# A change to a kernel

A Trainium2 kernel in Tile. Each change is traced through the code before it is run; then its result is given, and at the end why.

## The inputs

From the reference program:

~~~python
D_MODEL = 1024
BATCH = 1
SEQ = 512
DEPTH = 1
GRID_W = 64
CTX_LEN = 256
MIX_W = D_MODEL
GDN_W = MIX_W // 2
GDN_DK = 128
GDN_DV = 128
GDN_HEADS = GDN_W // GDN_DV
SSM_W = MIX_W - GDN_W
SSM_HEADDIM = 64
SSM_HEADS = SSM_W // SSM_HEADDIM
SSM_GROUPS = 2
SSM_STATE = 128
SHORT_CONV = 3
CHUNK = 64
D_FF = ((8 * D_MODEL // 3 + 127) // 128) * 128
FFN_CONV = 3
EPS = 1e-6
GDN_SPLITS = (GDN_HEADS * GDN_DK, GDN_HEADS * GDN_DK, GDN_HEADS * GDN_DV, GDN_W, 2 * GDN_HEADS, 2 * GDN_HEADS)
SSM_SPLITS = (SSM_W, SSM_W, SSM_GROUPS * SSM_STATE, SSM_GROUPS * SSM_STATE, 2 * SSM_HEADS)
IN_DIM = sum(GDN_SPLITS) + sum(SSM_SPLITS)
GDN_CONV_CH = 2 * GDN_HEADS * GDN_DK + GDN_HEADS * GDN_DV
SSM_CONV_CH = SSM_W + 2 * SSM_GROUPS * SSM_STATE
DEPTH_2 = 2
Q_BLOCK = 128
N_A = DEPTH_2 // 2
N_B = DEPTH_2 - N_A
ALPHA = (2.0 * DEPTH_2) ** 0.25
BETA = (8.0 * DEPTH_2) ** -0.25
A_HEAD_DIM = 64
A_HEADS = D_MODEL // A_HEAD_DIM
LORA_W = 64
LORA_A = 64
LORA_G = 128
def setup_inputs(seed=0):
    out = dict(first_inputs(seed))
    for name, value in second_inputs(seed + 1).items():
        if name != "x":
            out[name + "_2"] = value
    return out
def setup_inputs(seed=0):
    import zlib
    import numpy as np
    out = dict(_drawn_inputs(seed))
    spreads = {}
    factors = {'ctx': 3.745,
     'c_ctx': 5.155,
     'b_ada': 3.844,
     'norm1_g': 2.746,
     'gdn_norm_g': 6.624,
     'ssm_conv_b': 7.277,
     'ssm_D': 35.432,
     'ssm_norm_g': 4.793,
     'norm2_g': 3.63,
     'ffn_conv_b': 8.0,
     'a_w1_2': 8.0,
     'a_w2_2': 8.0,
     'a_a0_2': 7.003,
     'a_k_k_2': 19.452,
     'a_k_a_2': 5.488,
     'a_lnx_g_2': 5.904,
     'a_lnx_b_2': 8.0,
     'b_subln_g_2': 5.179}
    for name, (base, spread) in spreads.items():
        noise = np.random.default_rng([zlib.crc32(name.encode()), seed]).standard_normal(out[name].shape)
        drawn = base * np.exp(spread * noise) if base else spread * noise
        out[name] = jnp.asarray(drawn.astype(out[name].dtype))
    for name, factor in factors.items():
        out[name] = (out[name] * factor).astype(out[name].dtype)
    return out
~~~

## The kernel

This version passes the check below. Parts that the changes do not touch are left out, as marked.

~~~python
import math
from contextlib import contextmanager
import numpy as np
import concourse.bass as bass
from concourse import mybir
F32 = mybir.dt.float32
F32R = mybir.dt.float32r
AF = mybir.ActivationFunctionType
ALU = mybir.AluOpType
AX = mybir.AxisListType
PSUM = bass.MemoryType.PSUM
DRAM = bass.MemoryType.DRAM
# ... lines 13 to 75 left out
def _pack(i):
# ... lines 77 to 98 left out
    a["w_ada"] = _wt(i["w_ada"][0])
# ... lines 100 to 115 left out
    vec = {
        "rowp": rowp, "c": _cm(i["c"][0]), "cc": _cm(i["c_ctx"]), "b_ada": _cm(i["b_ada"][0]),
# ... lines 118 to 132 left out
def weave(*streams):
    done, parked = {}, []
    heap = [(0.0, i, g) for i, g in enumerate(streams)]
    while heap:
        heap.sort(key=lambda e: e[:2])
        t, i, g = heap.pop(0)
        try:
            y = next(g)
        except StopIteration:
            continue
        if isinstance(y, str):
            done[y] = t
            heap.append((t, i, g))
# ... lines 146 to 148 left out
        elif isinstance(y, tuple):
            if all(n in done for n in y):
                heap.append((max([t] + [done[n] for n in y]), i, g))
            else:
                parked.append((t, i, g, y))
        else:
            heap.append((t + y, i, g))
    assert not parked, [e[3] for e in parked]
def schedule(cost, *streams):
# ... lines 158 to 161 left out
    while live or parked:
# ... lines 163 to 171 left out
        before = dict(cost)
        try:
            y = next(g)
# ... lines 175 to 180 left out
        if isinstance(y, str):
            done.add(y)
            live.append((end, i, g))
        elif isinstance(y, tuple):
            parked.append((end, i, g, lambda y=y: all(n in done for n in y)))
        elif callable(y):
            parked.append((end, i, g, y))
        elif y is not None:
            live.append((end + y, i, g))
class Net:
    PERM = {"x": 8, "acc": 1, "s1": 1, "wr": 2, "wl": 2, "wh": 2, "small": 6, "vn": 4, "st": 10,
# ... lines 192 to 199 left out
    def phase(self, banks=None, **bufs):
        self.n += 1
        kw = {"bufs": 1, "reuse_waits": "tile"}
        with self.tc.tile_pool(name=f"phase{self.n}", **kw) as p:
            self.pools.append((p, bufs))
            if banks:
                assert sum(banks.values()) <= 8
                with self.tc.tile_pool(name=f"banks{self.n}", space=PSUM, **kw) as self.ps:
                    self.banks = banks
                    yield
            else:
                yield
            self.pools.pop()
    def tile(self, tag, shape=(128, L), dt=F32):
        self.n += 1
        pool, bufs = next((p, b[tag]) for p, b in reversed(self.pools) if tag in b)
        return pool.tile(list(shape), dt, tag=tag, name=f"{tag}_{self.n}", bufs=bufs)
    def keep(self, name, shape, dt=F32):
        self.n += 1
        return self.pk.tile(list(shape), dt, tag=name, name=f"{name}_{self.n}", bufs=1)
    def scratch(self, name, shape, bufs=1):
        self.n += 1
        return self.pd.tile(list(shape), F32, tag=name, name=f"{name}_{self.n}", bufs=bufs)
    def bank(self, tag="mm"):
        self.n += 1
        return self.ps.tile([128, 512], F32, tag=tag, name=f"{tag}_{self.n}", bufs=self.banks[tag])
    def C(self, k, lo=0, hi=None):
        o, w = self.coff[k]
        return self.cst[:, o + lo:o + (w if hi is None else hi)]
    def V(self, k, lo=0, n=None):
        o, w = self.voff[k]
        return self.vec[:, o + lo:o + (w if n is None else lo + n)]
    def show(self, name, ap):
        if name in self.dbg:
            self.nc.sync.dma_start(self.dbg[name], ap)
# ... lines 235 to 239 left out
    def mm(self, out, l, r, **kw):
        full = l.dtype == F32R and r.shape[-1] >= 256
        self.spend("pe", out, 0.0, 2400.0 if full else 600.0 if l.shape[-1] > 64 else 790.0)
        self.last_mm = self.nc.tensor.matmul(out, l, r, **kw).ins
# ... lines 244 to 255 left out
    def tt(self, out, a, b, op):
        self.spend("dve", out, 0.06, 960.0)
        self.nc.vector.tensor_tensor(out, a, b, op=op)
# ... lines 259 to 269 left out
    def unit(self, src, kt=8, tags=("wh", "wl")):
# ... lines 271 to 287 left out
    def mm3(self, ps, wh, wl, ah, al, first, last):
        mm = self.mm
        mm(ps, wh, ah, start=first, stop=False)
        mm(ps, wh, al, start=False, stop=False)
        mm(ps, wl, ah, start=False, stop=last)
    def gemm(self, ps, w, acts, kt=8):
# ... lines 294 to 296 left out
    def acts_of(self, k):
        if k == len(self.acts):
            self.acts.append((self.tile("a", dt=F32R), self.tile("a", dt=F32R)))
# ... lines 300 to 304 left out
    def last_gemms(self, srcs, acts, add, stats, prepare, tags, following=()):
        self.acts, us, kt = [], [], len(acts)
        for i, t in enumerate(TOKENS):
            for m in range(8):
                if i == 0:
                    us.append(self.unit(srcs[m], kt, tags[m]))
# ... lines 311 to 318 left out
    def first_gemms(self, srcs, prepare, ready, banks=None):
        us = self.units + [self.unit(w, tags=("wh", "wl") if i < 2 else ("wx", "wx"))
                           for i, w in enumerate(srcs) if i >= len(self.units)]
        self.units = []
        ps = [self.bank(b) for b in banks or ["mm"] * len(srcs)]
# ... lines 324 to 342 left out
    def add_square(self, acc, x, first, n=L):
        if first:
            self.act(acc, x, AF.Square)
        else:
            s = self.tile("se", (128, n))
            self.act(s, x, AF.Square)
            self.tt(acc, acc, s, ALU.add)
    def rstd_of(self, acc, n=L):
        ps = self.bank("l2")[:, :n]
        self.mm(ps, self.C("ones"), acc, start=True, stop=True)
        r = self.tile("lt", (128, n))
        self.act(r, ps, AF.Ln, scale=1.0 / 1024, bias=self.C("val", 0, 1))
        self.act(r, r, AF.Exp, scale=-0.5)
        return r
    def rms_stats(self, t):
        ps, acc = self.bank("l2")[:, t], self.acc[:, t]
        self.mm(ps, self.C("ones"), acc, start=True, stop=True)
        self.act(acc, ps, AF.Ln, scale=1.0 / 1024, bias=self.C("val", 0, 1))
# ... lines 361 to 363 left out
        if m == 0 and t.start == 0:
            self.acc = self.tile("acc")
        self.add_square(self.acc[:, t], x, m == 0, 256)
    def silu_gate(self, out, x, n=L):
        e = self.tile("se", (128, n))
        self.act(e, x, AF.Exp, scale=-1.0)
        self.sigmoid_tail(e)
        self.tt(out, x, e, ALU.mult)
    def sigmoid_tail(self, e):
        self.ts(e, e, 1.0, ALU.add, 1e19, ALU.min)
        self.act(e, e, AF.Ln)
        self.act(e, e, AF.Exp, scale=-1.0)
    def run(self):
        tc, nc = self.tc, self.nc
        nc.scalar.preload_act_table_set("natural_log_exp_and_others")
        with tc.tile_pool(name="perm", bufs=1) as self.pk, \
                tc.tile_pool(name="dscratch", bufs=1, space=DRAM) as self.pd:
            self.pools = [(self.pk, self.PERM)]
            self.setup()
            for f in (self.block1, self.ffn, self.rwkv, self.mlp0, self.attention, self.mlp1):
                f()
                if self.stop == f.__name__:
                    return
    def setup(self):
        nc = self.nc
        self.vec = self.keep("vec", self.a["vec"].shape)
        nc.sync.dma_start(self.vec, self.a["vec"])
        self.cst = self.keep("cst", self.a["cst"].shape)
        nc.scalar.dma_start(self.cst, self.a["cst"])
        self.selr = self.keep("selr", [128, 64], F32R)
        self.round(self.selr, self.C("sel"))
    def conditions(self):
        e = self.tile("small", (128, 16))
        self.act(e[:, 0:8], self.V("c"), AF.Exp, scale=-1.0)
        self.act(e[:, 8:16], self.V("cc"), AF.Exp, scale=-1.0)
        self.ts(e, e, 1.0, ALU.add)
        self.recip(e, e)
        self.cs = self.keep("csilu", (128, 8, 2))
        self.tt(self.cs[:, :, 0], self.V("c"), e[:, 0:8], ALU.mult)
        self.tt(self.cs[:, :, 1], self.V("cc"), e[:, 8:16], ALU.mult)
    def norm1(self):
        nc = self.nc
        self.mod, modc = self.keep("mod", (128, 48)), self.keep("modc", (128, 16))
        gx, gc = self.tile("small", (128, 8)), self.tile("small", (128, 8))
        sc, sx = self.tile("acc", (128, LC)), self.tile("s1")
        cn, xn = [], []
        for k in range(4):
            t = self.tile("sA", (128, 2, LC))
            nc.scalar.dma_start(t, self.a["ctxT"][k * 256:(k + 1) * 256, :].rearrange("(a p) t -> p a t", p=128))
            cn += [t[:, 0], t[:, 1]]
        for k in range(KT):
            xn.append(self.tile("x"))
            nc.scalar.dma_start(xn[k], self.a["xT"][k * 128:(k + 1) * 128, :])
        for k in range(KT):
            self.add_square(sc, cn[k], k == 0, LC)
        for k in range(KT):
            self.add_square(sx, xn[k], k == 0, L)
        rc, rx = self.rstd_of(sc, LC), self.rstd_of(sx, L)
        tags = (["pq"] * 2 + ["ps", "a"]) * 8
        self.hc, self.hx = [], []
        for q in range(4):
            two = slice(2 * q, 2 * q + 2)
            ps = self.bank("pA")[:, 0:8].rearrange("p (i m t) -> p i m t", i=2, t=2)
            for m in range(2):
                for i in range(2):
                    for half in range(2):
                        w = self.tile(tags.pop(0), (128, 4, 128))
                        nc.sync.dma_start(w, self.a["w_ada"][8 * i + 2 * q + m, :, 4 * half:4 * half + 4])
                        for k in range(4):
                            self.mm(ps[:, i, m], w[:, k], self.cs[:, 4 * half + k], start=half + k == 0, stop=half + k == 4)
            for mod, g, t in ((modc, gc, 1), (self.mod, gx, 0)):
                mv = mod[:, 0:16].rearrange("p (i m) -> p i m", i=2)[:, :, two]
                self.tt(mv, ps[:, :, :, t], self.V("b_ada", 0, 16).rearrange("p (i m) -> p i m", i=2)[:, :, two], ALU.add)
                self.stt(g[:, two], mv[:, 1], 1.0, self.V("n1")[:, two], ALU.add, ALU.mult)
            for k in (2 * q, 2 * q + 1):
                t = self.tile("hc", (128, 2, LC), F32R)
                self.hc.append((t[:, 0], t[:, 1]))
                self.hx.append((self.tile("a", dt=F32R), self.tile("a", dt=F32R)))
                for v, g, r, mod, (hi, lo) in ((cn[k], gc, rc, modc, self.hc[k]), (xn[k], gx, rx, self.mod, self.hx[k])):
                    self.stt(v, v, g[:, k:k + 1], r, ALU.mult, ALU.mult)
                    self.act(hi, v, bias=mod[:, k:k + 1])
                    self.stt(lo, v, mod[:, k:k + 1], hi.bitcast(F32), ALU.add, ALU.subtract)
        self.show("hx0", self.hx[0][0].bitcast(F32))
    def ada2(self):
        ws = []
        def load(m):
            w = self.tile(("wh", "wl")[m % 2], (128, 8, 128))
            self.nc.sync.dma_start(w, self.a["w_ada"][m])
            ws.append(w)
        for m in range(16, 20):
            load(m)
        for m in range(16, 48):
            ps = self.bank("l2")[:, 0:1]
            with self.tc.issue_after(self.last_mm):
                for k in range(8):
                    self.nc.tensor.matmul(ps, ws[m - 16][:, k], self.cs[:, k, 0:1], start=k == 0, stop=k == 7)
            self.tt(self.mod[:, m:m + 1], self.V("b_ada", m, 1), ps, ALU.add)
            if m < 44:
                load(m + 4)
            yield
        self.show("mod", self.mod)
    def block1(self):
        with self.phase({"mm": 3, "l2": 2, "pA": 3}, sA=16, hc=8, pq=8, ps=6, ct=3, se=3, lt=3, AB=2, Hc=2, S=10):
            self.mixers()
            self.out_proj()
    def mixers(self):
        nc = self.nc
        self.conditions()
        self.norm1()
        self.P, self.rows, self.pair, self.G = {}, {}, {}, {}
        self.S, self.mix = {}, []
        def run(g):
            for _ in g:
                pass
        def proj(*names):
            for n in names:
                self.project(n.rstrip('0123456789'), int(n[-1]) if n[-1].isdigit() else 0)
        def gc(h):
            run(self.gdn_prep("c", (h, h + 1), "sA", "pA"))
            run(self.gdn_chain("c", (h, h + 1), "sA", "pA"))
        ada = self.ada2()
        def gx(h, tag, bk, n=0):
            i = 0
            for g in (self.gdn_prep, self.gdn_chain):
                for _ in g("x", (h,), tag, bk):
                    i += n
                    while i >= 8:
                        next(ada, None)
                        i -= 8
        def rs(w, n): run(self.row_scalars(w, n))
        def sc(): run(self.ssd_states("c", LC, None))
        def sx(): run(self.ssd_states("x", L, self.H))
        def so(): run(self.ssd_out(self.H))
        proj("small")
        rs("c", LC)
        rs("x", L)
        proj("k0", "v0", "k1", "v1")
# ... lines 501 to 515 stand in the diff
            self.gdn_gate(h)
        self.ssd_gate()
    def projections(self):
        order = [("small", 0)]
        for h in range(4):
            order += [("k", h), ("v", h)]
        order += [("xs", i) for i in range(4)] + [("B", i) for i in range(2)]
        order += [("zg", i) for i in range(4)] + [("zs", i) for i in range(4)] + [("C", 0), ("C", 1)] + [("q", i) for i in range(4)]
        for nm, i in order:
            self.project(nm, i)
            yield 5.2 if nm in ("q", "C", "zg", "zs") else 7.7
            yield f"{nm}{i}"
    def gdn_c(self):
        for h in (0, 2):
            yield ("rowsc", f"v{h + 1}")
            yield from self.gdn_prep("c", (h, h + 1), "sA", "pA")
            yield from self.gdn_chain("c", (h, h + 1), "sA", "pA")
            yield f"Sc{h}"
    def gdn_x(self, h0):
        tag, bk = (("sA", "pA"), ("a", "mm"))[h0]
        yield ("rowsx", "Sc2", "q3")
        yield 30.0 * h0
        for h in (h0, h0 + 2):
            yield from self.gdn_prep("x", (h,), tag, bk)
            yield from self.gdn_chain("x", (h,), tag, bk)
    def ssd(self):
        yield ("rowsc", "B1", "Sc0")
        yield from self.ssd_states("c", LC, None)
        yield ("rowsx", "q3", "ada2")
        yield from self.ssd_states("x", L, self.H)
        yield from self.ssd_out(self.H)
    COLS = {"small": 0, "k": 1, "v": 5, "q": 9, "xs": 13, "B": 17, "C": 19, "zg": 21, "zs": 25}
    def project(self, nm, i):
        w = self.unit(self.a["w_in"][self.COLS[nm] + i])
        for which, acts, n in (("c", self.hc, LC), ("x", self.hx, L)):
            if which == "c" and nm in ("q", "C", "zg", "zs"):
                continue
            ps = self.bank()[:, :n]
            self.gemm(ps, w, acts)
            if nm == "small":
                o = self.tile("sA", (64, n))
                self.act(o, ps[:64], AF.Identity, scale=self.C("sgn")[:64], bias=self.V("rowp", 1, 1)[:64])
            elif nm in ("zg", "zs"):
                o = self.tile("ct")
                self.silu_gate(o, ps, n)
                self.P[which, nm, i] = self.scratch("spz", (128, n), 8)
                self.nc.sync.dma_start(self.P[which, nm, i], o)
                continue
            else:
                if which == "c":
                    if i % 2 == 0:
# ... lines 567 to 573 stand in the diff
                    self.conv3(t, ps, [self.V("gcw", 12 * y + j, 1) for y in range(3)], None, n)
                else:
                    j = {"xs": 0, "B": 4, "C": 6}[nm] + i
                    self.conv3(t, ps, [self.V("scw", 8 * y + j, 1) for y in range(3)], self.V("scb", j, 1), n)
                self.silu_gate(o, t, n)
                if nm in ("q", "k"):
                    self.l2norm(o, n, 128.0 ** -0.5 if nm == "q" else 1.0)
            self.P[which, nm, i] = o
            self.show(f"{which}_{nm}{i}", o)
    def conv3(self, t, ps, w, b, n):
        if b is None:
            self.act(t, ps, AF.Copy, scale=w[1])
        else:
            self.act(t, ps, AF.Identity, scale=w[1], bias=b)
        self.stt(t[:, 1:n], ps[:, 0:n - 1], w[0], t[:, 1:n], ALU.mult, ALU.add)
        self.stt(t[:, 0:n - 1], ps[:, 1:n], w[2], t[:, 0:n - 1], ALU.mult, ALU.add)
    def l2norm(self, o, n, scale):
        t = self.tile("lt", (128, n))
        self.act(t, o, AF.Square)
        ps = self.bank("l2")[:, :n]
        self.mm(ps, self.C("ones"), t, start=True, stop=True)
        self.act(t, ps, AF.Ln, bias=self.C("val", 0, 1))
        self.act(t, t, AF.Exp, scale=-0.5)
        self.stt(o, o, scale, t, ALU.mult, ALU.mult)
    def row_scalars(self, which, n):
        nc = self.nc
        yield ("small0",)
        y = self.P[which, "small", 0]
        t, sp, val, gcum = (self.tile("sA", (64, n)) for _ in range(4))
        coef = self.tile("small", (128, 1))
        self.act(coef, self.V("rowp", 0, 1), AF.Exp)
        self.ts(coef, coef, -1.0, ALU.mult)
        self.stt(t, y, -1.0, y, ALU.mult, ALU.min)
        self.act(t, t, AF.Exp)
        self.act(t, t, AF.Ln, bias=1.0)
        self.stt(sp, y, 0.0, t, ALU.max, ALU.add)
        self.ts(val, sp, coef[:64], ALU.mult)
        self.ts(t, sp, 1e-19, ALU.max)
        self.act(t, t, AF.Ln)
        yield 5.0
        rm = self.tile("sA", (64, n))
        self.copy(rm.rearrange("p (b i) -> p b i", i=128),
                              self.C("rmask")[0:64].unsqueeze(1).to_broadcast([64, n // 128, 128]))
        nc.vector.tensor_tensor_scan(gcum[0:32], rm[0:32], val[0:32], 0.0, ALU.mult, ALU.add)
        nc.vector.tensor_tensor_scan(gcum[32:64, ::-1], rm[32:64, ::-1], val[32:64, ::-1], 0.0, ALU.mult, ALU.add)
        yield 3.0
        ra, rb = self.tile("sA", (128, n)), self.tile("sA", (128, n))
        self.copy(ra[0:64], gcum)
        self.ts(y, val, self.C("mb")[:64], ALU.mult)
        self.stt(ra[64:128], t, self.C("md")[:64], y, ALU.mult, ALU.add)
        for off, cs in ((0, 64), (64, 128)):
            for d in range(2):
                g = gcum[32 * d:32 * d + 32].rearrange("p (c i) -> p c i", i=cs)
                last = g[:, :, cs - 1:cs] if d == 0 else g[:, :, 0:1]
                o = rb[off + 32 * d:off + 32 * d + 32].rearrange("p (c i) -> p c i", i=cs)
                self.tt(o, last.to_broadcast([32, n // cs, cs]), g, ALU.subtract)
        yield 4.0
        nb = n // 128
        tk = self.tile("AB", (128, nb, 2, 128))
        for b in range(0, nb, 2):
            pst = self.bank("pA")
            for bb in (b, b + 1):
                for v, src in enumerate((ra, rb)):
                    o = ((bb - b) * 2 + v) * 128
                    self.tr(pst[:, o:o + 128], src[:, bb * 128:(bb + 1) * 128], self.C("ident"))
            self.act(tk[:, b:b + 2].rearrange("p a b c -> p (a b c)"), pst, AF.Copy)
        rh = self.keep("rh" + which, (128, n), F32R)
        self.round(rh[0:64], gcum)
        self.tt(rh[64:128], gcum, rh[0:64].bitcast(F32), ALU.subtract)
        v = tk.rearrange("p b v (h d r) -> p v h d r b", h=2, d=2)
        gb, ke, kd, sb, xd = (self.keep(nm + which, (128, 2, h, nb)) for nm, h in
                              (("gbias", 4), ("kesc", 4), ("kdsc", 4), ("sbias", 8), ("xsc", 8)))
        for d in range(2):
            self.tt(gb[:, d], v[:, 0, 1, d, 4:8], v[:, 0, 0, d, 0:4], ALU.subtract)
            self.tt(kd[:, d], v[:, 0, 1, d, 4:8], v[:, 1, 0, d, 0:4], ALU.add)
            self.tt(sb[:, d], v[:, 0, 1, d, 8:16], v[:, 0, 0, d, 8:16], ALU.subtract)
            self.tt(xd[:, d], v[:, 0, 1, d, 8:16], v[:, 1, 1, d, 8:16], ALU.add)
            self.act(ke[:, d], v[:, 0, 0, d, 0:4], AF.Exp)
        self.act(kd, kd, AF.Exp)
        self.act(xd, xd, AF.Exp)
# ... lines 654 to 659 left out
    def inverse(self, src, masks, dirs, tag, bk, out=None, rows=("AB", "AB")):
# ... lines 661 to 665 left out
        D, off = (self.tile(tag, (128, nb, 64)) for _ in range(2))
        self.tt(D, src, mask(masks[0]), ALU.mult)
        comp, U16, pr = (self.tile("small", (128, nb, 16)) for _ in range(3))
        nc.vector.tensor_reduce(comp, D.rearrange("p b (r i) -> p b i r", r=4), AX.X, ALU.add)
        AB = self.broadcast_rows(flat(comp), rows)
# ... lines 671 to 673 left out
        for j in range(15):
            for lo, hi, d in dirs:
# ... lines 676 to 678 left out
                self.tt(o, AB(jj)[:, lo:hi, a:z], U16[:, lo:hi, jj:jj + 1].to_broadcast([128, hi - lo, z - a]), ALU.mult)
# ... lines 680 to 686 left out
        def prod(l, r):
            ps = self.bank(bk)
# ... lines 689 to 694 left out
        ps = prod(lambda b, s: off[s, b], T)
        FT = [self.tile(tag, (128, 4, 2, 64)) for _ in range(2)]
# ... lines 697 to 714 left out
    def broadcast_rows(self, comp, tags):
# ... lines 716 to 719 left out
        AB = [self.tile(tag, (128, n, 128)) for tag in tags]
        for i, t in enumerate(AB):
            nc.sync.dma_start(t.rearrange("p j b -> p (j b)"),
                              bass.AP(tensor=sd.tensor, offset=sd.offset + 128 * n * i, ap=[[2048, 8], [0, 16], [1, 128 * n]]))
        return lambda j: AB[j // n][:, j % n].rearrange("p (b i) -> p b i", i=16)
    def gdn_prep(self, which, heads, tag, bk):
# ... lines 726 to 733 left out
        mm, ident = self.mm, self.C("ident")
# ... lines 735 to 738 left out
        for src, dst in ((kT, ktok), (vT, vtok)):
            ps = self.bank(bk)
# ... lines 741 to 744 left out
        G = self.bank(bk)
# ... lines 746 to 756 left out
        for d in range(2):
            ps = self.bank(bk)
# ... lines 759 to 765 left out
            gl.append(g1)
# ... lines 767 to 772 left out
            if x:
# ... lines 774 to 776 left out
                wq = [self.tile(tag, (128, 2, 4, 64)) for _ in range(2)]
# ... lines 778 to 783 left out
            WQ.append(wq)
            yield 3.5
        UB = [self.tile(tag, (128, 4, 128)) for _ in range(2)]
        for t in UB:
            self.clear(t)
        yield from self.inverse(AT, ("m16", "nmo"), ((0, 4, 0), (4, 8, 1)), tag, bk, UB, ("x",) * 4 if tag == "a" else ("AB",) * 2)
# ... lines 790 to 796 left out
        for d in range(2):
            pw, pu = self.bank(bk), self.bank(bk)
# ... lines 799 to 808 left out
            ut.append(u1)
            kd.append(scaled("kd", d))
            yield 2.5
        self.G[which, h0] = (WQ, QK, kd, gl, ut)
    def gdn_chain(self, which, heads, tag, bk):
        nc, S = self.nc, self.S
        x, h0 = which == "x", heads[0]
        nbh = 4 // len(heads)
        mm = self.mm
        WQ, QK, kd, gl, ut = self.G.pop((which, h0))
        nch = 2 * nbh
        O = [self.tile(tag, (128, 4, 128)) for _ in range(2)] if x else None
        for step in range(nch):
            for i, h in enumerate(heads):
                for d in range(2):
# ... lines 824 to 827 left out
                    s0 = S.get((h, d))
                    ps = self.bank(bk)
# ... lines 830 to 840 left out
                    if not (x and step == nch - 1):
                        p2 = ps[:, 128:256]
                        mm(p2, kd[d][W, b, :], vn[W], start=True, stop=True)
                        s1 = self.tile("S", (128, 128))
# ... lines 845 to 848 left out
                        S[h, d] = s1
# ... lines 850 to 855 left out
        else:
            for h in heads:
                self.show(f"S{h}0", S[h, 0])
                self.show(f"S{h}1", S[h, 1])
    def gdn_gate(self, h):
        nc = self.nc
        o = self.P["o", h]
        ms = self.tile("st", (128, 4))
        for b in range(4):
            sq = self.tile("vn", (128, 128))
            self.act(sq, o[:, b], AF.Square, accum_out=ms[:, b:b + 1])
        self.act(ms, ms, AF.Ln, scale=1.0 / 128, bias=self.C("val", 0, 1))
        self.act(ms, ms, AF.Exp, scale=-0.5)
        for b in range(4):
            self.act(o[:, b], o[:, b], AF.Copy, scale=ms[:, b:b + 1])
        ps = self.bank("l2")
        for b in range(4):
            self.tr(ps[:, b * 128:(b + 1) * 128], o[:, b, :], self.C("ident"))
        z = self.tile("ct")
        nc.sync.dma_start(z, self.P["x", "zg", h])
        self.stt(z, ps, self.V("gng"), z, ALU.mult, ALU.mult)
        self.show(f"mix{h}", z)
        self.mix.append(self.split(z, "sA"))
    def ssd_states(self, which, n, H0):
# ... lines 880 to 882 left out
        mm, ident = self.mm, self.C("ident")
        if x:
            xtok = [t[:, i] for t in (self.tile("wr", (128, 2, 512)) for _ in range(2)) for i in range(2)]
            bt = self.tile("wl", (128, 2, 2, 2, 128))
            btok = [bt[:, 0], bt[:, 1]]
            hs = [t[:, i] for t in (self.tile(w, (128, 2, 512)) for w in ("wh", "wh", "wl")) for i in range(2)]
        else:
            xtok = [self.tile("x", (128, 512)) for _ in range(nb)]
            btok = [self.tile("x", (128, 2, 2, 128))]
        for b in range(nb):
            ps = self.bank("l2")
# ... lines 894 to 897 left out
        for b in range(0, nb, 2):
            ps = self.bank("l2")
# ... lines 900 to 907 left out
        for d in range(2):
            for h in range(8):
                ps = self.bank("l2")[:, :n]
# ... lines 911 to 917 left out
        for d in range(2):
            Hd = None if H0 is None else H0[d]
            for step in range(nb):
# ... lines 921 to 925 left out
                xd = self.tile("lt")
                self.tt(hv(xd), hv(xtok[b]), R["xd"][:, d, :, b].unsqueeze(2).to_broadcast([128, 8, 64]), ALU.mult)
                ps = self.bank("l2")
                for g in range(2):
                    mm(ps[:, g * 256:(g + 1) * 256], btok[b // 2][:, b % 2, g, :], xd[:, g * 256:(g + 1) * 256], start=True, stop=True)
                Hn = hs.pop() if x else self.tile("Hc" if step == nb - 1 else "lt")
# ... lines 932 to 938 left out
            if not x:
                res[d] = Hd
                self.show(f"H{d}", Hd)
        self.H = res
    def ssd_out(self, H):
        nc = self.nc
        R = self.rows["x"]
        mm = self.mm
        CB = []
        for g in range(2):
            ps = self.bank("l2")
# ... lines 950 to 955 left out
            CB.append(cb)
        acc, self.Y = self.tile("acc"), []
        for t in range(4):
            g = t // 2
            py = self.bank("mm")
            for hh in range(2):
                h = 2 * t + hh
                E = []
                for d in range(2):
                    ps = self.bank("l2")
                    r = 32 * d + 8 + h
                    mm(ps, self.selr[:, r:r + 1].to_broadcast([128, 128]), R["rh"], start=True, stop=True)
                    e = self.tile("se", (128, 4, 128))
# ... lines 969 to 972 left out
                    E.append(e)
# ... lines 974 to 979 left out
            self.stt(y, self.P["x", "xs", t], self.V("sD", t, 1), py, ALU.mult, ALU.add)
            for d in range(2):
                pe = self.bank("l2")
# ... lines 983 to 986 left out
                e = self.tile("lt")
                self.act(e, pe, AF.Exp)
                po = self.bank("l2")
# ... lines 990 to 994 left out
            z = self.tile("ct")
# ... lines 996 to 998 left out
            self.Y.append(y)
            yield 3.0
        self.yacc = acc
    def ssd_gate(self):
        ps = self.bank("l2")
        self.mm(ps, self.C("ones"), self.yacc, start=True, stop=True)
        r = self.tile("lt")
        self.act(r, ps, AF.Ln, scale=1.0 / 512, bias=self.C("val", 0, 1))
        self.act(r, r, AF.Exp, scale=-0.5)
        for t in range(4):
            z = self.Y[t]
            self.stt(z, z, self.V("sng", t, 1), r, ALU.mult, ALU.mult)
            self.show(f"mix{4 + t}", z)
            self.mix.append(self.split(z, "sA"))
    def out_proj(self):
        self.x = []
        self.gs = self.keep("gs2", (128, 8))
        self.stt(self.gs, self.mod[:, 32:40], 1.0, self.V("n2"), ALU.add, ALU.mult)
        def add(m, t, ps):
            xin = self.tile("ct", (128, 256))
            self.nc.scalar.dma_start(xin, self.a["xT"][m * 128:(m + 1) * 128, t])
            if t.start == 0:
                self.x.append(self.tile("x"))
            self.stt(self.x[m][:, t], ps, self.mod[:, 16 + m:17 + m], xin, ALU.mult, ALU.add)
            self.add_rms(m, t)
            if t.start:
                self.show(f"x1_{m}", self.x[m])
        tags = [("wh", "wl")] * 2 + [("pq",) * 4] * 2 + [("hc",) * 4] * 2 + [("ps",) * 4, ("AB",) * 2]
        self.last_gemms(self.a["w_out"], self.mix, add, self.rms_stats, self.modulated, tags,
                        (self.a["w_gate"][0], self.a["w_up"][0]))
    def modulated(self, k, t):
        hi, lo = self.acts_of(k)
        sh = self.mod[:, 24 + k:25 + k]
        v = self.tile("ct", (128, 256))
# ... lines 1033 to 1035 left out
    def ffn(self):
        with self.phase({"mm": 7, "l2": 1}, h=32, ct=4, se=4, lt=1, wx=4):
            self.conv_glu()
    def conv_glu(self):
# ... lines 1040 to 1049 left out
        for f0, nf in ((0, 8), (8, 8), (16, 6)):
            hid = []
            for f in range(f0, f0 + nf):
                t = self.tile("ct")
# ... lines 1054 to 1056 left out
                hid.append(self.split(t, "h"))
            w = [down[m, :, f0:f0 + nf, :] for m in range(8)]
            def add(m, t, ps):
                x = self.x[m][:, t]
                self.stt(x, ps, self.mod[:, 40 + m:41 + m], x, ALU.mult, ALU.add)
# ... lines 1062 to 1068 left out
            else:
                tags = [("wh", "wl")] * 2 + [("wx", "wx")] * 2 + [("h",) * 4] * 4
                self.last_gemms(w, hid, add, self.rms_stats, self.final_norm, tags)
    def final_norm(self, k, t):
        x = self.x[k][:, t]
        self.stt(x, x, self.V("nf", k, 1), self.acc[:, t], ALU.mult, ALU.mult)
    def conv2d(self, t, ps, f):
        tv = t.rearrange("p (y x) -> p y x", x=64)
        pv = ps.rearrange("p (y x) -> p y x", x=64)
        w = lambda dy, dx: self.V("fcw", 22 * (3 * (dy + 1) + dx + 1) + f, 1)
        self.act(t, ps, AF.Identity, scale=w(0, 0), bias=self.V("fcb", f, 1))
# ... lines 1080 to 1094 left out
    def norm_stats(self, t):
        ones, mean, r = self.C("ones"), self.s1[:, t], self.acc[:, t]
        ps = self.bank("l2")
        p1, p2 = (ps[:, h] for h in TOKENS)
        self.mm(p1, ones, mean, start=True, stop=True)
        self.mm(p2, ones, r, start=True, stop=True)
# ... lines 1101 to 1106 left out
    def norm_apply(self, l, k, t):
# ... lines 1108 to 1110 left out
        self.act(x, x, AF.Identity, scale=self.V("lng", 8 * l + k, 1), bias=self.V("lnb", 8 * l + k, 1))
        if t.start:
            self.show(f"x{3 + l}_{k}", self.x[k])
# ... lines 1114 to 1118 left out
    def rwkv(self):
        self.rc = self.keep("rc", (128, 24))
        self.ts(self.rc[:, 0:8], self.V("w0"), -1.0, ALU.mult)
        self.ts(self.rc[:, 8:16], self.V("a0"), -1.0, ALU.mult)
        self.ts(self.rc[:, 16:24], self.V("k_a"), -1.0, ALU.mult, 1.0, ALU.add)
        self.xd = self.scratch("spx", (8, 128, 512))
        self.spill = {nm: self.scratch("sp" + nm, (8, 128, 512)) for nm in ("kk", "kp", "pc", "rate")}
        with self.phase(gh=2):
            with self.phase({"mm": 3, "d0": 2, "d1": 2}, lw=4, xx=3, b=16, lh=2, ct=2, se=1, d0=5, d1=5, w2=6, cm=1):
                self.time_projections()
            with self.phase({"mm": 2, "r0": 2, "r1": 2, "r2": 2}, r0=8, r1=8, r2=8, R0=4, R1=4, AB=4, w2=6, rr=4):
                self.time_mix()
        with self.phase({"mm": 6, "l2": 2}, o=2, se=3):
            self.finish_output()
    def time_projections(self):
        nc = self.nc
        maps = []
        for i, nm, parts in ((0, "w_l1", ((1, HALF[0]), (4, HALF[1]))), (1, "w_g1", ((5, slice(0, 128)),))):
            w, wm = self.tile("lw", (128, 8, 128)), self.tile("lw", (128, 8, 128))
            nc.sync.dma_start(w, self.a[nm][0])
            for m, c in parts:
                mu = self.V("mu", 8 * m, 8).unsqueeze(2).to_broadcast([128, 8, c.stop - c.start])
                self.tt(wm[:, :, c], w[:, :, c], mu, ALU.mult)
            maps.append((self.bank(f"d{i}"), w, wm))
        self.shift, self.kvr = {nm: [(self.tile("b", dt=F32R), self.tile("b", dt=F32R)) if nm == "k" else self.tile("a")
                                     for _ in range(8)] for nm in "kvr"}, {}
        for t in TOKENS:
            for k in range(8):
                if t.start:
                    self.final_norm(k, t)
                    nc.scalar.dma_start(self.xd[k], self.x[k])
                    self.show(f"xb_{k}", self.x[k])
# ... lines 1151 to 1159 left out
                for nm, m in (("k", 2), ("v", 3), ("r", 0)):
                    o = self.tile("ct", (128, 256)) if nm == "k" else self.shift[nm][k][:, t]
                    self.stt(o, d, self.V("mu", 8 * m + k, 1), x, ALU.mult, ALU.add)
# ... lines 1163 to 1166 left out
        hid, t = self.tile("ct"), self.tile("se")
        ps = maps[0][0]
# ... lines 1169 to 1173 left out
        t = self.tile("se")
# ... lines 1175 to 1197 left out
        ps = self.bank()
# ... lines 1199 to 1204 left out
    def decays_and_rates(self, i):
        nc, tag = self.nc, f"d{i}"
        for t in range(i, 8, 2):
# ... lines 1208 to 1213 left out
            sg, pc, rate, sq, kk = (self.tile(tag) for _ in range(5))
            self.act(sg, pd, AF.Exp, scale=-1.0, bias=self.rc[:, t:t + 1])
            self.act(sq, k, AF.Square, scale=self.V("k_k", t, 1))
# ... lines 1217 to 1230 left out
            self.stt(kk, k, self.V("k_k", t, 1), sq, ALU.mult, ALU.mult)
            nc.sync.dma_start(self.spill["kk"][t], kk)
            self.act(sq, rate, AF.Identity, scale=self.V("k_a", t, 1), bias=self.rc[:, 16 + t:17 + t])
# ... lines 1234 to 1244 left out
    def time_mix(self):
# ... lines 1246 to 1248 left out
        tags = (("r0", ["R0"] * 4, "r0"), ("r1", ["R1"] * 4, "r1"), ("r2", ["wh", "wl"] * 2, "r2"))
        def load(t, tag):
            o = []
            for nm in ("pc", "kk", "rate", "kp"):
                o.append(self.tile(tag))
                self.nc.sync.dma_start(o[-1], self.spill[nm][t])
            return o
        def run(g):
            for _ in g:
                pass
        ops = [load(t, tags[t][0]) for t in range(3)]
        for t in range(8):
            if t > 2:
                run(self.plain("v", t))
            run(self.plain("r", t))
            nxt = []
            def ahead():
                if t + 3 < 8:
                    ops.append(load(t + 3, tags[t % 3][0]))
            run(self.wkv_pair(t, *tags[t % 3], ops[t], ahead))
        run(self.heads_projections())
    def heads_projections(self):
        self.part = []
        for lo, hi in ((0, 4), (4, 7)):
            yield tuple(f"o{t}" for t in range(lo, hi))
            for m in range(8):
# ... lines 1275 to 1282 left out
                if lo == 0:
                    self.part.append(self.tile("a"))
# ... lines 1285 to 1288 left out
    def finish_output(self):
# ... lines 1290 to 1293 left out
        def product(m, t):
            ps = self.bank()[:, t]
            self.mm3(ps, hi[m], lo[m], o[0][:, t], o[1][:, t], True, True)
            if t.start == 0:
                self.x.append(self.tile("x"))
# ... lines 1299 to 1304 left out
    def wkv_pair(self, t, tag, tags2, bk, ops, ahead):
        nc, mm = self.nc, self.mm
# ... lines 1307 to 1315 left out
        def prod(to, l, r, ps=None):
            ps = ps or [self.bank(bk)] * 2
# ... lines 1318 to 1339 left out
        inv = self.inverse(prod(own, B, lambda c, h: A[:, c, h])[0], ("n16", "po"), ((0, 8, 0),), tag, bk)
        yield next(inv) - 3.0
# ... lines 1342 to 1344 left out
        ps = prod(far, v, lambda c, h: eye[h])
# ... lines 1346 to 1348 left out
        self.stt(sq, r, self.V("r_k", t, 1), kp, ALU.mult, ALU.mult)
        ps = self.bank(bk)
# ... lines 1351 to 1359 left out
        ps = prod(far, K, lambda c, h: A[:, c, h])
# ... lines 1361 to 1365 left out
        ps = prod(far, K, lambda c, h: R[:, c, h])
# ... lines 1367 to 1370 left out
        ps = [self.bank(bk) for _ in range(2)]
# ... lines 1372 to 1379 left out
        for c in range(8):
            ps = self.bank(bk)
# ... lines 1382 to 1421 left out
        ps = prod(own, Y.rearrange("p c i -> p (c i)"), lambda c, h: eye[h])[0]
        yo = self.tile(tag)
        self.act(yo, ps.rearrange("p c i -> p (c i)"), AF.Identity, scale=self.V("lxg", t, 1), bias=self.V("lxb", t, 1))
        self.tt(vb, vb, yo, ALU.add)
        ps = self.bank(bk)
# ... lines 1427 to 1430 left out
    def mlp(self, l, prepare, following=()):
        with self.phase({"mm": 6, "l2": 2}, h=32, ct=4, se=3, wx=6):
# ... lines 1433 to 1435 left out
            for g in range(4):
                hid = []
                for f in range(8 * g, 8 * g + 8):
# ... lines 1439 to 1444 left out
                    t = self.tile("ct")
# ... lines 1446 to 1450 left out
                    hid.append((hi, lo))
# ... lines 1452 to 1462 left out
                else:
                    tags = [("wh", "wl")] * 2 + [("wx", "wx")] * 3 + [("h",) * 4] * 3
# ... lines 1465 to 1474 left out
    def attention(self):
        with self.phase({"mm": 2, "pv": 2, "l2": 2, "at": 2}, oa=16, vt=8, kq=6, e=6, aT=3, AB=1, w2=2, ct=3, se=3, wx=4):
            self.attention_body()
    def attention_body(self):
        nc = self.nc
        mm, ident = self.mm, self.C("ident")
        bt = self.tile("AB", (32, 2, 640))
# ... lines 1482 to 1485 left out
        for i in range(2):
            ps = self.bank("l2")
# ... lines 1488 to 1495 left out
        self.ts(g1, self.V("slg"), 1.0 - LAMBDA_INIT, ALU.mult)
# ... lines 1497 to 1504 left out
        for t in range(8):
# ... lines 1506 to 1510 left out
            tmp = self.tile("ct")
# ... lines 1512 to 1517 left out
            vt.append(o)
        outs = []
        for t in range(8):
            if t % 4 == 0:
                bias = self.tile("AB", (128, 4, 512))
# ... lines 1523 to 1526 left out
            for w, sc in ((self.a["w_kv"][t], 1.0), (self.a["w_q"][t], 0.125)):
# ... lines 1528 to 1531 left out
                kq.append(o)
            outs.append(self.attend(t, kq[0], kq[1], bias[:, t % 4], vt[t], nlam, g1))
        outs = [self.split(o, "oa") for o in outs]
        self.x = []
        def add(m, t, ps):
            x = self.tile("ct", (128, 256))
            nc.scalar.dma_start(x, spill[m][:, t])
            if t.start == 0:
                self.x.append(self.tile("x"))
            self.stt(self.x[m][:, t], x, ALPHA, ps, ALU.mult, ALU.add)
            self.add_stats(m, t)
        tags = [("wh", "wl")] * 2 + [("wx", "wx")] * 2 + [("vt",) * 4] * 2 + [("kq",) * 4, ("e",) * 4]
# ... lines 1544 to 1559 left out
    def attend(self, t, k, q, bias, vt, nlam, g1):
        nc = self.nc
        mm, ident = self.mm, self.C("ident")
        po = self.bank("pv")
        for b in range(4):
            n = 128 * (b + 1)
            p, w = [], []
            for s in HALF:
                ps = self.bank("l2")
# ... lines 1569 to 1575 left out
                p.append(e)
                w.append(st)
# ... lines 1578 to 1588 left out
        ms = self.tile("st", (128, 4))
        for b in range(4):
            sq = self.tile("vn", (128, 128))
            self.act(sq, pv[:, b], AF.Square, accum_out=ms[:, b:b + 1])
        self.act(ms, ms, AF.Ln, scale=1.0 / 128, bias=self.C("val", 1, 2))
        self.act(ms, ms, AF.Exp, scale=-0.5)
        y = self.tile("ct", (128, 4, 128))
        self.tt(y, pv, ms.unsqueeze(2).to_broadcast([128, 4, 128]), ALU.mult)
        ps = self.bank("at")
# ... lines 1598 to 1600 left out
        self.act(o, ps, AF.Copy, scale=g1)
        return o
def kernel(**inputs):
# ... lines 1604 to 1610 left out
    with tile.TileContext(nc) as tc:
        Net(tc, a, out, coff, voff).run()
    r = run_bass_kernel_spmd(nc, [arrays], core_ids=[0])
    return np.ascontiguousarray(r.results[0]["out"].T)[None]
~~~

## The check

Each version is built for the chip and then run in the instruction-level simulator with its race detector on. The run must end, and the outputs must be finite and agree with the reference within bounds. A version can fail by a data race, a semaphore race, a deadlock, NaN or inf, wrong values, a read of memory that it has not written, or a refusal by the build. The simulator fills memory that was never written with NaN and refuses most reads of bytes that still belong to an earlier tile. Tile gives a tile its slot at its first write; tiles of one tag take their slots in the order in which the code first writes them, while other ready work may be reordered; a deadlock over slots is found when the kernel is built.

## Change 1, to the kernel above

~~~diff
--- before.py
+++ after.py
@@ -501,15 +501,15 @@
         gc(0)
         proj("k2", "v2", "k3", "v3")
         gc(2)
+        proj("q0")
+        gx(0, "sA", "pA")
         proj("xs0", "xs1", "xs2", "xs3", "B0", "B1")
         sc()
-        proj("q0", "q1", "q2", "q3")
-        gx(0, "sA", "pA")
-        proj("C0", "C1", "zg0", "zg1", "zg2", "zg3", "zs0", "zs1", "zs2", "zs3")
-        gx(1, "a", "mm", 4)
-        gx(2, "sA", "pA", 4)
-        gx(3, "a", "mm", 4)
-        run(ada)
+        proj("q2")
+        gx(2, "sA", "pA")
+        proj("q1", "q3", "C0", "C1", "zg0", "zg1", "zg2", "zg3", "zs0", "zs1", "zs2", "zs3")
+        gx(3, "sA", "pA")
+        gx(1, "a", "mm")
         sx()
         so()
         for h in range(4):
@@ -567,7 +567,7 @@
                         self.pair[nm, i // 2] = self.tile("x", (128, 2, LC))
                     o = self.pair[nm, i // 2][:, i % 2]
                 else:
-                    o = self.tile({"k": "pq", "v": "pq", "q": "hc", "C": "hc"}.get(nm, "ps"))
+                    o = self.tile({"k": "pq", "v": "pq", "q": "x", "C": "hc"}.get(nm, "ps"))
                 t = self.tile("ct", (128, n))
                 if nm in ("q", "k", "v"):
                     j = {"q": 0, "k": 4, "v": 8}[nm] + i
~~~

### Trace

1. The diff, hunk by hunk.
- Hunk 1, `mixers`: `proj("q0")` and `gx(0, "sA", "pA")` move ahead of the xs/B projections and `sc()`. `q2` and `gx(2)` follow `sc()`. `q1`, `q3`, C, zg and zs are projected after `gx(2)`. `gx(3)` moves from tags `"a"`/`"mm"` to `"sA"`/`"pA"` and runs before `gx(1, "a", "mm")`. The argument `4` is dropped from three `gx` calls, and `run(ada)` is deleted. Touched: the generator `ada`, `self.mod`, tags `sA`, `a`, `x`, `AB`, `wh`, `wl`, banks `pA`, `mm`, `l2`.
- Hunk 2, `project`: the x-side `q` outputs take tag `"x"` (8 slots in `PERM`) in place of `"hc"`.

2. Who still advances `ada`? `ada = self.ada2()` only creates the generator; its body runs on `next`. In `gx`, `n=0` is the default, `i = 0`, and each yield does `i += n`, then `while i >= 8: next(ada, None)`. The four calls are now `gx(0, "sA", "pA")`, `gx(2, "sA", "pA")`, `gx(3, "sA", "pA")` and `gx(1, "a", "mm")`, all with n = 0. First yield: i = 0. Middle yield: i = 0. Last yield: i = 0. The `while` body is never entered. The rest of `mixers` is printed in full: `sx()`, `so()`, the `gdn_gate` loop, `ssd_gate()`. None names `ada`. It is a local of `mixers`, so nothing outside reaches it. The method `ssd` that waits on `"ada2"` is not called from `mixers`. No instruction of `ada2` is traced.

3. What goes with the removed block? The loads `w_ada[16..47]` into `wh`/`wl`, 32 groups of 8 matmuls in `l2` banks, the `issue_after(self.last_mm)` edges, and the writes `self.tt(self.mod[:, m:m + 1], self.V("b_ada", m, 1), ps, ALU.add)` for m = 16 to 47. The slot uses and ordering edges only lessen pressure when gone. The writes are data.

4. Who else writes `self.mod`? It is `self.keep("mod", (128, 48))`. In `norm1` the write is through `mv = mod[:, 0:16].rearrange("p (i m) -> p i m", i=2)[:, :, two]`. For q = 0 this covers columns 0, 1, 8, 9; for q = 2 columns 4, 5, 12, 13; for q = 3 columns 6, 7, 14, 15. The union is 0 to 15. No other printed line writes `self.mod`. Columns 16 to 47, bytes 64 to 191 of each partition's row, have no writer.

5. First readers. `block1` calls `self.out_proj()` after `self.mixers()`. Its third line is `self.stt(self.gs, self.mod[:, 32:40], 1.0, self.V("n2"), ALU.add, ALU.mult)`, which reads columns 32 to 39. Its other input, `vec`, arrives in `setup`, so this instruction is ready from `norm1` onward and may be scheduled early. Later readers are `self.mod[:, 16 + m:17 + m]` in `add` (16 to 23), `self.mod[:, 24 + k:25 + k]` in `modulated` (24 to 31) and `self.mod[:, 40 + m:41 + m]` in `conv_glu` (40 to 47). Does the tile have a slot? It does, from the first write in `norm1`. The pool `perm` stays open for the whole kernel and the tag `mod` has one tile with `bufs=1`, so these bytes never belonged to an earlier tile. The read lands on bytes never written, on every schedule. The simulator either stops at that read or hands back the NaN fill, which `gs` carries into the modulated activations.

6. A deadlock over slots would stop the build before that read, so tag `x` is counted next. Each tile is at most 2 KiB per partition: `(128, 512)` or `(128, 2, 256)` fp32. Writes in code order: `xn[0..7]` take all 8 slots and are freed at the end of `norm1`. `proj("k0", "v0", "k1", "v1")` writes pairs k0 and v0 (2 live), read by `gc(0)`. Pairs k1 and v1 follow, read by `gc(2)`. After both, 0 need be live.

7. New order from there. `q0` is written: 1 live. `gx(0)` has tag `"sA"`, so its inverse uses `("AB",) * 2` and takes no `x`. `q0` is read inside `gx(0)`; the reading lines of `gdn_prep` are left out. The xs/B projections write pairs xs0, xs1 and B0: 3 tiles. `sc()` adds `xtok` for nb = 2 and one `btok`: 3 more. The peak is 6, or 7 if `q0` were still held, against 8. `q2` comes after `sc()` has released its six. `q1` and `q3` are then live together: 2. `gx(3)` consumes `q3` on `AB` rows. `gx(1, "a", "mm")` takes `("x",) * 4` while `q1` may be live: 5. If all four q tiles were kept as `P["o", h]` until `gdn_gate`, the count in `gx(1)` is 4 + 4 = 8, which still fits there; the line that sets `P["o", h]` is left out. Tag `x` shows no cycle.

8. Tag `a` and the activations. `self.hx` holds 16 tiles of tag `a`, read by every x-side projection. The only `gx` on tag `"a"` is `gx(1)`, placed after the last `proj(...)`, whose final item is `zs3`. So all readers of `hx` precede the first new `a` write in code order, and no projection waits on a slot its own input blocks.

9. Tags `hc`, `ps`, `sA`. `hc` (8 slots) holds the 8 context activations, last read by `B1` on the c side. From the projections it now receives only `C0` and `C1`, both after `B1`. `ps` (6) receives xs0 to xs3, B0, B1: exactly 6, as before. `sA` (16) now serves `gx(0)`, `gx(2)`, `gx(3)`. If each head leaves an output tile on its tag until `gdn_gate`, `gx(3)` starts with two held, where the old `gx(2)` had one. The peak of `gdn_prep` is in left-out lines, so the total cannot be formed; this stays a possible build deadlock, not a shown one. `ssd_states` on the c side takes `x`, `lt`, `Hc` in its printed lines.

10. Moved reads. `gx(0)` needs `P["x","q",0]`, k0, v0, `rows["x"]` and `S[0, d]`: written by `proj("q0")`, `proj("k0", "v0", "k1", "v1")`, `rs("x", L)` and `gc(0)`, all earlier. `gx(2)` follows `proj("q2")` and `gc(2)`. `gx(3)` and `gx(1)` follow `proj("q1", "q3", ...)`. The 10 slots of `S` hold 8 context states plus 2 in flight; each head's chain replaces its own two, whichever head goes first. `wr`, `wh`, `wl` are engine-legal SBUF tiles, and `sx()` takes them after the last `unit`. The q tile stays fp32 SBUF, so operand legality is the same on tag `x`. Banks stay 3 + 2 + 3 = 8.

11. Weighing. Certain on every schedule: `self.mod[:, 16:48]` has lost its only writer, and `out_proj` reads `self.mod[:, 32:40]`. Possible only: a slot deadlock on `sA` at build, resting on lines left out. The fault at its source is a read of never-written SBUF; NaN in `gs`, `x` and the output would be its consequence should the read be let through. The forecast is a failure on the uninitialised read of `self.mod`, with NaN as the second likeliest form.

Verdict before the run: it reads memory that it has not written, or goes out of bounds (chance of passing: 2 in 100).

### Result

The version read memory that it had not written, or went out of bounds.

~~~text
RuntimeError: Attempt to read data for sbuf tensor mod_7_81 (id: 11) accessed memory that's uninitialized
~~~

## Trying a fix

Steps 2 and 4 found this fault: `ada` is never advanced, so columns 16 to 47 have no writer. The `mod_7_81` of the message is the `mod` tile of `norm1`. A repair must run the generator before `out_proj`; the deleted `run(ada)` ahead of `sx()` does so.

~~~diff
--- before.py
+++ after.py
@@ -511,4 +511,5 @@
         gx(3, "sA", "pA")
         gx(1, "a", "mm")
+        run(ada)
         sx()
         so()
~~~

`run(ada)` traces all 32 column writes before `out_proj`, so every later read of `self.mod` waits for them. The failing version reached the simulator, so its `sA` and `x` slots already built. The loads rotate through two `wh` and two `wl` slots, each freed by its matmuls, and `sx()` takes those tags afterwards, as before the change. All `issue_after` edges point back to an earlier matmul. A hidden later fault is the small remaining risk. Chance of passing: 93 in 100.

The patched version passed the check.

The run confirms that the 32 columns lacked a writer and that the restored `run(ada)` cures it with every slot count still building; the patched version was not run on a chip. The new `gx` order and the `x` tag for `q` stay. Given up is the deletion of that one line. The dropped argument `4` is not restored, so all of `ada2` is traced behind `gx(1, "a", "mm")`, and `issue_after` orders its matmuls behind the matmul that `self.last_mm` names by then.

## Why change 1 failed

The deciding rule comes from the message: the simulator refuses most reads of bytes that no instruction has written, this one among them. Before the change, the argument `4` advanced the generator during three `gx` calls and `run(ada)` drained what was left, all ahead of `out_proj`.

The code settles that a chip would be harmed too (not run): `out_proj`, `modulated` and `conv_glu` would use stale bytes in place of values computed from `w_ada`.

The trace in hindsight. Steps 2 and 4 decided it, and both hold. The result settles the doubt of step 5: the simulator stops at the read and passes no NaN on. It also settles steps 7 and 9, which rested on left-out lines of `gdn_prep` and on the unseen setter of `P["o", h]`: the build completed, so tags `x` and `sA` gave no slot deadlock, and the patched version keeps that order and passes. Step 10 also leaned on left-out readers in `gdn_prep` and `gdn_chain`.

To carry over. When a change drops a call or an argument that drives a generator, count how many times the generator is still advanced, since a body that is never advanced traces no instruction. List the columns that body wrote and check each later reader of the tile against the writers that remain.
